# Stick-breaking and dilated attention layer followed by a grouped mixture of experts

A Trainium2 kernel in Tile, and a series of changes to it. Each change is traced through the code, then its result is given.

The kernel turns the input by TensorE transposes, runs eight stick-breaking and eight dilated attention heads, projects them, normalises, and routes each of 256 tokens to two experts of one group of four. Sixteen experts then run in eight pairs: up to `CAP` tokens each are gathered by one-hot matmuls, pass gate, up and down matmuls, and are spread back into `acc`, the last pair's into PSUM sums seeded from it; `overflow` treats experts with more tokens under a runtime `tc.If`. Expert weights stream through a ring of SBUF slots, each refilled by `load_next` when `taken` reports its last row read. PSUM is split into eight banks by tag: three `mm`, two `z`, one `tr`, two `om`. The framework inserts the semaphores and hands out slots, while `tc.manual_schedule` keeps TensorE in code order through the expert pairs.

## The inputs

The reference program's inputs, by name, type and shape:

~~~text
x: float32 [1, 256, 1024]
w_in: float32 [1, 1024, 3072]
g_sb: float32 [1, 512]
g_dil: float32 [1, 512]
w_out: float32 [1, 1024, 1024]
ln1_g: float32 [1, 1024]
ln1_b: float32 [1, 1024]
ln2_g: float32 [1, 1024]
ln2_b: float32 [1, 1024]
rel_bias: float32 [32, 8]
w_router: float32 [1024, 16]
b_router: float32 [16]
w_gate: float32 [1, 16, 1024, 1024]
w_up: float32 [1, 16, 1024, 1024]
w_down: float32 [1, 16, 1024, 1024]
~~~

## The kernel

This version passes the check below.

~~~python
import math
from collections import defaultdict
from contextlib import ExitStack
from functools import partial
import numpy as np
import concourse.bass as bass
import concourse.tile as tile
from concourse import bacc, bass_utils, mybir
from concourse.bass import ds
from concourse._compat import with_exitstack
F32 = mybir.dt.float32
I32 = mybir.dt.int32
AF = mybir.ActivationFunctionType
ALU = mybir.AluOpType
AX = mybir.AxisListType
D = 1024
T = 256
NT = T // 128
DH = 64
HG = 8
NP = HG // 2
NB = 32
MAX_DIST = 2048
PATTERNS = ((128, 1), (512, 4), (2048, 16))
E = 16
GRP = 4
EPG = E // GRP
FF = 1024
CAP = 64
ALPHA = 2.0 ** 0.25
LN_EPS = 1e-5
RMS_EPS = 1e-6
NEG = -1e30
C_ID, C_IOTA, C_EPS, C_N = 0, 128, 192, 194
R_EL, R_GW, R_LT, R_N = 0, 64, 80, 208
A_BD, A_MASK, A_REL, A_N = 0, 128, 512, 896
def constants():
    i = np.arange(128)
    c = np.zeros((128, C_N), np.float32)
    c[:, C_ID:C_ID + 128] = np.eye(128)
    c[:, C_IOTA:C_IOTA + CAP] = np.arange(1, CAP + 1)[None, :]
    c[:, C_EPS] = RMS_EPS
    c[:, C_EPS + 1] = LN_EPS
    r = np.zeros((128, R_N), np.float32)
    e = np.arange(EPG)
    r[:, R_EL:R_EL + 64] = np.tile((e[None, :] < e[:, None]).reshape(-1), GRP)[None, :]
    r[:, R_GW:R_GW + E] = np.repeat(np.arange(GRP, 0, -1), EPG)[None, :]
    r[:, R_LT:R_LT + 128] = i[:, None] < i[None, :]
    a = np.zeros((128, A_N), np.float32)
    a[:, A_BD:A_BD + 128] = (i[:, None] // DH == i[None, :] // DH) / DH
    strict = np.where(i[None, :] < i[:, None], 0.0, NEG)
    a[:, A_MASK:A_MASK + 384] = np.concatenate([strict, np.zeros((128, 128)), strict], 1)
    rel = a[:, A_REL:]
    d = 255 - np.arange(384)
    dp = np.maximum(d, 0)
    exact = NB // 2
    large = exact + (np.log(np.maximum(dp, 1).astype(np.float32) / np.float32(exact))
                     / np.float32(math.log(MAX_DIST / exact)) * (NB - exact)).astype(np.int32)
    bucket = np.where(dp < exact, dp, np.minimum(large, NB - 1))
    rel[bucket, np.arange(384)] = 1.0
    n = sum(((d >= 0) & (d <= w) & (d % r_ == 0)).astype(np.int32) for w, r_ in PATTERNS)
    rel[NB] = np.where(n > 0, np.log(np.maximum(n, 1).astype(np.float64)), NEG)
    return c, r, a
EARLY = 18
LATE = 3
ONCE = 2
W_IN, W_OUT = 12, 4
ALONE, PAIRED = 2, 96
FIRST = 8
LATER = 40
CUT = 128
PIECES = ((4, 4, 4, 4, 4), (4, 4, 4, 4, 2))
LAG = 3
BANKS = {"mm": 3, "z": 2, "tr": 1, "om": 2}
SPARE = 6
@with_exitstack
def trunk(ctx: ExitStack, tc: tile.TileContext, x, w_in, g_sb, g_dil, w_out, ln1_g, ln1_b, ln2_g, ln2_b,
          rel_bias, w_router, b_router, w_gate, w_up, w_down, cst_d, rou_d, att_d, out):
    nc = tc.nc
    x, out = x[0], out[0]
    w_in, w_out = w_in[0], w_out[0]
    w_exp = [w_gate[0], w_up[0], w_down[0]]
    def pool(stack, name, bufs=1, **kw):
        return stack.enter_context(tc.tile_pool(name=name, bufs=bufs, reuse_waits="tile", **kw))
    base = pool(ctx, "base")
    dram = pool(ctx, "dram", space=bass.MemoryType.DRAM)
    ps = pool(ctx, "ps", space=bass.MemoryType.PSUM)
    def bank(name):
        return ps.tile([128, 512], F32, name=name, bufs=BANKS[name])
    def follow(i, after, reason):
        tc.add_manual_dep(i.ins, after.ins.name, mybir.DependencyInfo(mybir.DependencyClass.NoSync,
                                                                      mybir.DependencyReason.DATA), reason=reason)
    late = []
    def slot(i):
        p = base if i < EARLY or i == EARLY + LATE else late[0]
        return p.tile([128, 2, D], F32, name=f"s{i}")
    OT, YS = EARLY + LATE, EARLY + LATE + 1
    def load_win(i, col, parts=(4, 4), between={}):
        src = w_in[:, col:col + 512].rearrange("(j p) f -> p j f", j=8)
        halves = [slot(2 * i + h).rearrange("p a b -> p (a b)").rearrange("p (j f) -> p j f", j=4) for h in range(2)]
        j = 0
        for n in parts:
            if j in between:
                between[j]()
            nc.sync.dma_start(halves[j // 4][:, j % 4:j % 4 + n], src[:, j:j + n])
            j += n
        return lambda j: halves[j // 4][:, j % 4]
    def warm(p, a, n, after=None):
        for i in range(n):
            i = nc.tensor.matmul(p[:, 0:128], a, a, start=True, stop=True)
            if after:
                follow(i, after, "in the wait that comes next")
    xs = base.tile([128, NT, D], F32, name="xs")
    cst = base.tile([128, C_N], F32, name="cst")
    def load_x(t, c):
        nc.sync.dma_start(xs[:, t, c * 512:(c + 1) * 512], x[t * 128:(t + 1) * 128, c * 512:(c + 1) * 512])
    load_x(0, 0)
    nc.scalar.dma_start(cst, cst_d)
    nc.scalar.preload_act_table_set("natural_log_exp_and_others")
    c_vs = load_win(0, 1024, (1, 1, 2, 2, 2), {2: lambda: load_x(0, 1)})
    load_x(1, 0)
    load_x(1, 1)
    ident = cst[:, C_ID:C_ID + 128]
    iota = cst[:, C_IOTA:C_IOTA + CAP]
    eps_rms = cst[:, C_EPS:C_EPS + 1]
    eps_ln = cst[:, C_EPS + 1:C_EPS + 2]
    ln_col = base.tile([128, 2, 8], F32, name="ln_col")
    ln1 = base.tile([128, 2, D], F32, name="ln1")
    pos1 = base.tile([128, NT, E], F32, name="pos1")
    gate = base.tile([128, NT, E], F32, name="gate")
    gate_ov = base.tile([128, NT, E], F32, name="gate_ov")
    cnt_i = base.tile([128, E], I32, name="cnt_i")
    most_i = base.tile([128, 1], I32, name="most_i")
    def picked(pair, t):
        pick = late[0].tile([128, 2, CAP], F32, name=f"pick{t}", bufs=1)
        i = nc.vector.tensor_tensor(pick, iota[:, None, :].to_broadcast([128, 2, CAP]),
                                    pos1[:, t, 2 * pair:2 * pair + 2][:, :, None].to_broadcast([128, 2, CAP]),
                                    op=ALU.is_equal)
        if pair:
            follow(i, turned[-1], "the pair before has been gathered")
        return pick.rearrange("p a b -> p (a b)")
    def gather(xp, t):
        pick = picked(0, t)
        for j in range(8):
            nc.tensor.matmul(xp[j // 4][:, j % 4 * 128:(j % 4 + 1) * 128], xs[:, t, j::8], pick,
                             start=t == 0 and j % 4 == 0, stop=t == NT - 1 and j % 4 == 3, skip_group_check=True)
    def turned_back(dst, src, j):
        return nc.vector.tensor_scalar(dst, src, ln_col[:, 0, j:j + 1], ln_col[:, 1, j:j + 1],
                                       op0=ALU.mult, op1=ALU.add)
    turned = []
    def by_model():
        return late[0].tile([128, 8, 128], F32, name="xg", bufs=1)
    def gathered(xp):
        xg = by_model()
        for j in range(8):
            turned.append(turned_back(xg[:, j], xp[j // 4][:, j % 4 * 128:(j % 4 + 1) * 128], j))
        return xg
    seq = [(e, m, j) for e in range(E) for m in range(3) for j in range(8)]
    starts = [*range(0, ALONE, 2), *range(ALONE + 1, PAIRED, 2), *range(PAIRED, len(seq), 2)]
    todo = [seq[n:n + 1 if n == PAIRED - 1 else n + 2] for n in starts]
    todo[-16:] = todo[-12:-4] + [[(e, 2, 2 * q)] for q in range(4) for e in (E - 2, E - 1)]
    order, rest = [], []
    ring = {}
    def source(e, m):
        return w_exp[m][e].rearrange("(p j) f -> p j f", j=8)
    def load_columns(s, e, q):
        s = s.rearrange("p a b -> p (a b)").rearrange("p (j f) -> p j f", j=8)
        src = source(e, 2)[:, :, q * 256:(q + 1) * 256]
        def part(s, src, lo, hi, n):
            for j in range(0, 8, n):
                nc.sync.dma_start(s[:, j:j + n, lo:hi], src[:, j:j + n, lo:hi])
        split = 256 - CUT if q == 3 else 256
        part(s, src, 0, split, PIECES[e - E][q])
        if e == E - 2:
            rest.append((s, src))
        elif split < 256:
            part(*rest[-1], split, 256, PIECES[0][4])
            part(s, src, split, 256, PIECES[1][4])
        return s
    def load(g, i, s=None):
        s = slot(i) if s is None else s
        e, m, j = g[0]
        if e >= E - 2 and m == 2:
            ring[e, j // 2] = load_columns(s, e, j // 2)
            return
        if len(g) == 2 and g[1] == (e, m, j + 1):
            nc.sync.dma_start(s, source(e, m)[:, j:j + 2])
        else:
            for a, (e, m, j) in enumerate(g):
                nc.sync.dma_start(s[:, a], source(e, m)[:, j])
        for a, row in enumerate(g):
            ring[row] = s[:, a], i if a == len(g) - 1 else None
    def load_next(i):
        if todo:
            load(todo.pop(0), i)
        else:
            order.append(i)
    def taken(row, refill=True):
        i = ring.pop(row)[1]
        if refill and i is not None and i < EARLY + LATE:
            load_next(i)
        return i
    def widened(p, row, xg, i):
        w = ring[row][0].rearrange("p (q c r) -> p c q r", c=2, r=4)
        j = row[2]
        for c in range(2):
            nc.tensor.matmul(p[c * CAP:(c + 1) * CAP], xg[:, j, i * CAP:(i + 1) * CAP], w[:, c],
                             start=j == 0, stop=j == 7)
    def ln_rows(dst, g, b):
        for i, v in enumerate((g, b)):
            nc.scalar.dma_start(dst[0:1, i], v)
            nc.gpsimd.partition_broadcast(dst[:, i], dst[0:1, i])
    with ExitStack() as mix:
        p_o = pool(mix, "p_o", side="right")
        oT = slot(OT).rearrange("p a b -> p (a b)").rearrange("p (n t) -> p n t", n=2 * NP)
        rou = p_o.tile([128, R_N], F32, name="rou")
        wr = p_o.tile([128, 8, E], F32, name="wr")
        br = p_o.tile([128, E], F32, name="br")
        g_row = p_o.tile([3 * HG, 128], F32, name="g_row")
        gT = p_o.tile([128, 3 * HG], F32, name="gT")
        ones = p_o.tile([128, 128], F32, name="ones")
        nc.vector.memset(ones, 1.0)
        warm(bank("tr"), ones, 6)
        with ExitStack() as att:
            sb = pool(att, "p_x", side="right")
            wk = pool(att, "att", 2)
            xT = sb.tile([128, 8, T], F32, name="xT")
            ac = wk.tile([128, A_N], F32, name="ac", bufs=1)
            nc.sync.dma_start(ac, att_d)
            nc.sync.dma_start(g_row[0:4], g_sb.rearrange("o (t p) -> (o t) p", p=128))
            nc.sync.dma_start(g_row[4:8], g_dil.rearrange("o (t p) -> (o t) p", p=128))
            nc.sync.dma_start(g_row[8:16], ln1_g.rearrange("o (t p) -> (o t) p", p=128))
            nc.sync.dma_start(g_row[16:24], ln1_b.rearrange("o (t p) -> (o t) p", p=128))
            rb = wk.tile([128, HG], F32, name="rb", bufs=1)
            nc.gpsimd.memset(rb, 0.0)
            nc.gpsimd.memset(rb[32:33], 1.0)
            nc.sync.dma_start(rb[0:NB], rel_bias)
            c_qs, c_ks = [load_win(i, c) for i, c in ((1, 0), (2, 512))]
            nc.sync.dma_start(wr, w_router.rearrange("(j p) e -> p j e", p=128))
            nc.sync.dma_start(br, bass.AP(tensor=b_router.tensor, offset=b_router.offset, ap=[[0, 128], [1, E]]))
            nc.sync.dma_start(ln_col[:, 0], ln1_g.rearrange("o (p j) -> (o p) j", j=8))
            nc.sync.dma_start(ln_col[:, 1], ln1_b.rearrange("o (p j) -> (o p) j", j=8))
            nc.sync.dma_start(rou, rou_d)
            ln_rows(ln1, ln1_g, ln1_b)
            nc.vector.tensor_scalar(ln1[:, 1], ln1[:, 1], ALPHA, None, op0=ALU.mult)
            c_vd, c_qd, c_kd = [load_win(i, c) for i, c in ((3, 2560), (4, 1536), (5, 2048))]
            wo = []
            for k in range(W_OUT):
                s = slot(W_IN + k)
                nc.sync.dma_start(s, w_out[k * 256:(k + 1) * 256].rearrange("(k p) d -> p k d", p=128))
                wo.append(s)
            def turn_x(t, j4):
                p = bank("mm")
                for j in range(4):
                    d = (j4 * 4 + j) * 128
                    i = nc.tensor.transpose(p[:, j * 128:(j + 1) * 128], xs[:, t, d:d + 128], ident)
                if t == j4 == 0:
                    warm(bank("tr"), ones, 3, i)
                dst = xT[:, j4 * 4:j4 * 4 + 4, t * 128:(t + 1) * 128]
                nc.any.tensor_copy(dst, p.rearrange("p (j k) -> p j k", j=4))
            turns = {(0, 0): (0, 0), (0, 2): (0, 1), (0, 7): (1, 0), (1, 2): (1, 1)}
            def values(w):
                v = sb.tile([128, NT, 512], F32, name="vv", bufs=2)
                for t in range(NT):
                    p = bank("mm")
                    for j in range(8):
                        if w is c_vs and (t, j) in turns:
                            turn_x(*turns[t, j])
                        nc.tensor.matmul(p, xT[:, j, t * 128:(t + 1) * 128], w(j), start=j == 0, stop=j == 7)
                    nc.any.tensor_copy(v[:, t], p)
                return v
            def keyed(w, i, name, scale, back=False):
                p = bank("mm")
                for j in range(8):
                    nc.tensor.matmul(p[:, 0:T], w(j)[:, i * 128:(i + 1) * 128], xT[:, j], start=j == 0, stop=j == 7)
                r = wk.tile([128, T], F32, name=name)
                if scale:
                    src = p[:, 0:T].rearrange("p (t q) -> p t q", t=NT)
                    nc.scalar.activation(r.rearrange("p (t q) -> p t q", t=NT), src[:, :, ::-1] if back else src,
                                         AF.Copy, scale=DH ** -0.5)
                else:
                    nc.vector.tensor_copy(r, p[:, 0:T])
                return r
            def logits(q, k):
                zs = [bank("z")[:, 0:384] for hh in range(2)]
                for lo, hi, kn in ((0, 128, 128), (128, 384, 256)):
                    for hh in range(2):
                        r = slice(hh * DH, (hh + 1) * DH)
                        t = lo // 128
                        nc.tensor.matmul(zs[hh][:, lo:hi], q[r, t * 128:(t + 1) * 128], k[r, 0:kn],
                                         start=True, stop=True)
                return zs
            def transposed(a, back=False):
                p = bank("tr")[:, 0:384]
                for b in range(3):
                    nc.tensor.transpose(p[:, b * 128:(b + 1) * 128], a[:, b * 128:(b + 1) * 128], ident)
                r = wk.tile([128, 384], F32, name="aT")
                src = p.rearrange("p (b q) -> p b q", b=3)
                nc.any.tensor_copy(r.rearrange("p (b q) -> p b q", b=3), src[:, :, ::-1] if back else src)
                return r
            def stick(z):
                zm = wk.tile([128, 384], F32, name="zm")
                nc.vector.tensor_tensor(zm, z, ac[:, A_MASK:A_MASK + 384], op=ALU.add)
                l = wk.tile([128, 384], F32, name="l")
                nc.vector.scalar_tensor_tensor(l, zm, -1.0, zm, op0=ALU.mult, op1=ALU.min)
                nc.scalar.activation(l, l, AF.Exp)
                nc.scalar.activation(l, l, AF.Ln, bias=1.0)
                nc.vector.scalar_tensor_tensor(l, zm, 0.0, l, op0=ALU.max, op1=ALU.add)
                s = wk.tile([128, 384], F32, name="s")
                for lo, hi in ((0, 128), (128, 384)):
                    nc.vector.tensor_tensor_scan(s[:, lo:hi][:, ::-1], l[:, lo:hi][:, ::-1],
                                                 zero.to_broadcast([128, hi - lo]), 0.0, op0=ALU.add, op1=ALU.add)
                nc.vector.tensor_tensor(s, zm, s, op=ALU.subtract)
                nc.scalar.activation(s, s, AF.Exp)
                return transposed(s)
            vec_d = dram.tile([HG, 384], F32, name="vec_d")
            def bias_vector():
                pvec = bank("mm")
                nc.tensor.matmul(pvec[0:HG, 0:384], rb, ac[:, A_REL:A_REL + 384], start=True, stop=True)
                vec = wk.tile([HG, 384], F32, name="vec", bufs=1)
                nc.scalar.copy(vec, pvec[0:HG, 0:384])
                nc.gpsimd.dma_start(vec_d, vec)
                pg = bank("mm")
                nc.tensor.transpose(pg[:, 0:3 * HG], g_row, ident[0:3 * HG, 0:3 * HG])
                nc.vector.tensor_copy(gT, pg[:, 0:3 * HG])
            def bias(h):
                f = wk.tile([128, 256], F32, name="f")
                nc.gpsimd.dma_start(f, bass.AP(tensor=vec_d.tensor, offset=vec_d.offset + h * 384,
                                               ap=[[1, 128], [1, 256]]))
                return f
            def dilated(z, f):
                st = wk.tile([128, 6], F32, name="st")
                l = wk.tile([128, 384], F32, name="l")
                s = wk.tile([128, 384], F32, name="s")
                spans = ((0, 128), (128, 384))
                for t, (lo, hi) in enumerate(spans):
                    nc.vector.tensor_tensor_reduce(l[:, lo:hi], z[:, lo:hi], f[:, 256 - (hi - lo):], 1.0, -3e38,
                                                   ALU.add, ALU.max, st[:, t:t + 1])
                nc.vector.tensor_scalar(st[:, 0:2], st[:, 0:2], -1.0, None, op0=ALU.mult)
                for t, (lo, hi) in enumerate(spans):
                    nc.scalar.activation(s[:, lo:hi], l[:, lo:hi], AF.Exp, bias=st[:, t:t + 1],
                                         accum_out=st[:, 2 + t:3 + t])
                nc.vector.reciprocal(st[:, 4:6], st[:, 2:4])
                for t, (lo, hi) in enumerate(spans):
                    nc.vector.tensor_scalar(s[:, lo:hi], s[:, lo:hi], st[:, 4 + t:5 + t], None, op0=ALU.mult)
                return transposed(s, True)
            zero = wk.tile([128, 1], F32, name="zero", bufs=1)
            nc.gpsimd.memset(zero, 0.0)
            def group(w_q, w_k, w_v, dil):
                v = values(w_v)
                for i in range(NP):
                    if not dil and i == 0:
                        bias_vector()
                    q = keyed(w_q, i, "q", True, dil)
                    k = keyed(w_k, i, "k", False)
                    fs = [bias(2 * i + hh) for hh in range(2)] if dil else None
                    zs = logits(q, k)
                    o = bank("om")
                    for hh in range(2):
                        h = 2 * i + hh
                        a = dilated(zs[hh], fs[hh]) if dil else stick(zs[hh])
                        c = slice(h * DH, (h + 1) * DH)
                        r = slice(hh * DH, (hh + 1) * DH)
                        nc.tensor.matmul(o[r, 0:T], v[:, 0, c], a[:, 0:256], start=True, stop=False)
                        nc.tensor.matmul(o[r, 128:T], v[:, 1, c], a[:, 256:384], start=False, stop=True)
                    sq = wk.tile([128, T], F32, name="sq", bufs=1)
                    nc.scalar.activation(sq, o[:, 0:T], AF.Square)
                    m = bank("om")
                    nc.tensor.matmul(m[:, 0:T], ac[:, A_BD:A_BD + 128], sq, start=True, stop=True)
                    rs = wk.tile([128, T], F32, name="rs", bufs=1)
                    nc.scalar.activation(rs, m[:, 0:T], AF.Ln, bias=eps_rms)
                    nc.scalar.activation(rs, rs, AF.Exp, scale=-0.5)
                    n = i + (NP if dil else 0)
                    nc.vector.scalar_tensor_tensor(oT[:, n], o[:, 0:T], gT[:, n:n + 1], rs, op0=ALU.mult, op1=ALU.mult)
            group(c_qs, c_ks, c_vs, False)
            group(c_qd, c_kd, c_vd, True)
        late.append(pool(ctx, "late"))
        first = [todo.pop(FIRST) for _ in range(ONCE)]
        for i in range(W_IN + W_OUT, EARLY):
            load_next(i)
        for i in range(W_IN):
            load_next(i)
        load(first[0], YS)
        for i in range(LATE):
            load_next(EARLY + i)
        wk = pool(mix, "post", 2, side="right")
        load(seq[ALONE:ALONE + 1], None, wk.tile([128, 1, D], F32, name="one", bufs=1))
        wg = wk.tile([128, 8, E], F32, name="wg", bufs=1)
        sums = wk.tile([128, 2, E], F32, name="sums", bufs=1)
        for i, w in enumerate((wg, wr)):
            nc.vector.tensor_tensor(w, wr, gT[:, HG * (i + 1):HG * (i + 2)][:, :, None].to_broadcast([128, 8, E]),
                                    op=ALU.mult)
            nc.vector.tensor_reduce(sums[:, i], w.rearrange("p j e -> p e j"), axis=AX.X, op=ALU.add)
        lp = bank("om")
        nc.tensor.matmul(lp[:, 0:2 * E], ones, sums.rearrange("p a e -> p (a e)"), start=True, stop=True)
        nc.vector.tensor_copy(sums[:, 0], lp[:, 0:E])
        nc.vector.tensor_tensor(sums[:, 1], br, lp[:, E:2 * E], op=ALU.add)
        parts = [[(0, 512), (512, 1024)], [(0, 512), (512, 896), (896, 1024)]]
        pr = [[bank("z" if lo > 512 * (1 - t) else "mm") for lo, hi in parts[t]] for t in range(NT)]
        def project(t, n, ks):
            lo, hi = parts[t][n]
            for k in ks:
                nc.tensor.matmul(pr[t][n][:, 0:hi - lo], oT[:, k, t * 128:(t + 1) * 128],
                                 wo[k // 2][:, k % 2, lo:hi], start=k == 0, stop=k == 7)
        def small(name, *shape):
            return wk.tile([128, *shape], F32, name=name)
        for t in range(NT):
            for n in range(len(parts[t])):
                project(t, n, range(0, 4))
        for i in range(W_OUT // 2):
            load_next(W_IN + i)
        hots = small("hot", NT, E)
        for t in range(NT):
            st = wk.tile([128, 3, 6], F32, name="bst")
            mv = wk.tile([128, 4], F32, name="mv")
            nT = by_model()
            lp = bank("om")
            def land(n):
                s = xs[:, t, slice(*parts[t][n])]
                nc.vector.scalar_tensor_tensor(s, s, ALPHA, pr[t][n][:, 0:parts[t][n][1] - parts[t][n][0]],
                                               op0=ALU.mult, op1=ALU.add)
                nc.vector.bn_stats(st[:, n], s)
            def turn(n, p):
                lo, hi = parts[t][n]
                for j in range(lo, hi, 128):
                    nc.tensor.transpose(p[:, j - lo:j - lo + 128], xs[:, t, j:j + 128], ident)
                nc.scalar.copy(nT[:, lo // 128:hi // 128], p[:, 0:hi - lo].rearrange("p (j c) -> p j c", c=128))
            def route(n):
                for j in range(parts[t][n][0] // 128, parts[t][n][1] // 128):
                    nc.tensor.matmul(lp[:, 0:E], nT[:, j], wg[:, j], start=j == 0, stop=j == 7)
            last = len(parts[t]) - 1
            for n in range(last):
                project(t, n, range(4, 8))
            land(0)
            turn(0, bank("tr"))
            project(t, last, range(4, 8))
            for n in range(1, last + 1):
                land(n)
                turn(n, bank("z" if n < last else "tr"))
            for n in range(last + 1):
                route(n)
            if t == NT - 1:
                load(first[1], OT)
                for i in range(W_OUT // 2, W_OUT):
                    load_next(W_IN + i)
            nc.vector.bn_aggr(mv[:, 0:2], st[:, 0:len(parts[t])].rearrange("p a b -> p (a b)"))
            rs = mv[:, 2:3]
            nc.scalar.activation(rs, mv[:, 1:2], AF.Ln, bias=eps_ln)
            nc.scalar.activation(rs, rs, AF.Exp, scale=-0.5)
            nc.vector.scalar_tensor_tensor(mv[:, 3:4], mv[:, 0:1], -1.0, rs, op0=ALU.mult, op1=ALU.mult)
            z = small("lg", E)
            p = small("p", E)
            st = small("rst", 5)
            nc.vector.scalar_tensor_tensor(z, sums[:, 0], mv[:, 3:4], sums[:, 1], op0=ALU.mult, op1=ALU.add)
            nc.vector.scalar_tensor_tensor(z, lp[:, 0:E], rs, z, op0=ALU.mult, op1=ALU.add)
            nc.vector.tensor_reduce(st[:, 0:1], z, axis=AX.X, op=ALU.max, negate=True)
            last_exp = nc.scalar.activation(p, z, AF.Exp, bias=st[:, 0:1])
            nc.scalar.activation(xs[:, t], xs[:, t], AF.Identity, scale=rs, bias=mv[:, 3:4])
            pe = p.rearrange("p (g e) -> p g e", g=GRP)
            ze = z.rearrange("p (g e) -> p g e", g=GRP)
            other = ze[:, :, None, :].to_broadcast([128, GRP, EPG, EPG])
            own = ze[:, :, :, None].to_broadcast([128, GRP, EPG, EPG])
            cmp = small("cmp", E, 2, EPG)
            ties = cmp[:, :, 1].rearrange("p (g a) b -> p g a b", g=GRP)
            before = rou[:, R_EL:R_EL + 64].rearrange("p (g a b) -> p g a b", g=GRP, a=EPG)
            nc.vector.tensor_tensor(ties, other, own, op=ALU.is_equal)
            nc.vector.tensor_tensor(cmp[:, :, 0].rearrange("p (g a) b -> p g a b", g=GRP), other, own, op=ALU.is_gt)
            nc.vector.tensor_tensor(ties, ties, before, op=ALU.mult)
            rank = small("rank", GRP, EPG)
            nc.vector.tensor_reduce(rank.rearrange("p g e -> p (g e)"), cmp.rearrange("p e a b -> p e (a b)"),
                                    axis=AX.X, op=ALU.add)
            top = small("top", GRP, EPG)
            nc.vector.scalar_tensor_tensor(top, rank, 1.5, pe, op0=ALU.is_lt, op1=ALU.mult)
            two = small("two", E)
            nc.vector.tensor_scalar(two, rank.rearrange("p g e -> p (g e)"), 1.5, None, op0=ALU.is_lt)
            gs = small("gs", 2, GRP)
            nc.vector.tensor_reduce(gs[:, 0], top, axis=AX.X, op=ALU.add)
            nc.vector.tensor_reduce(st[:, 1:2], gs[:, 0], axis=AX.X, op=ALU.max)
            nc.vector.scalar_tensor_tensor(gs[:, 1], gs[:, 0], st[:, 1:2], rou[:, R_GW:R_GW + E:EPG],
                                           op0=ALU.is_ge, op1=ALU.mult)
            nc.vector.tensor_reduce(st[:, 2:3], gs[:, 1], axis=AX.X, op=ALU.max)
            hot = hots[:, t]
            nc.vector.scalar_tensor_tensor(hot, rou[:, R_GW:R_GW + E], st[:, 2:3], two,
                                           op0=ALU.is_equal, op1=ALU.mult)
            pp = bank("om")
            for b in range(t):
                nc.tensor.matmul(pp[:, 0:E], ones, hots[:, b], start=b == 0, stop=False)
            nc.tensor.matmul(pp[:, 0:E], rou[:, R_LT:R_LT + 128], hot, start=t == 0, stop=True)
            nc.vector.scalar_tensor_tensor(pos1[:, t], pp[:, 0:E], 1.0, hot, op0=ALU.add, op1=ALU.mult)
            if t == 0:
                xp = [bank("mm") for j4 in range(2)]
            if t:
                gather(xp, t)
            with tc.high_priority(offset=-LATER):
                if not t:
                    gather(xp, t)
                nc.vector.scalar_tensor_tensor(gate[:, t], p, 1.0, hot, op0=ALU.mult, op1=ALU.mult,
                                               accum_out=st[:, 3:4])
                nc.vector.reciprocal(st[:, 4:5], st[:, 3:4])
                nc.vector.tensor_scalar(gate[:, t], gate[:, t], st[:, 4:5], None, op0=ALU.mult)
                nc.vector.scalar_tensor_tensor(gate_ov[:, t], pos1[:, t], CAP + 0.5, gate[:, t],
                                               op0=ALU.is_gt, op1=ALU.mult)
        xg = gathered(xp)
        with tc.high_priority(offset=-LATER):
            pp = bank("om")
            for t in range(NT):
                nc.tensor.matmul(pp[:, 0:E], ones, hots[:, t], start=t == 0, stop=t == NT - 1)
            nc.vector.tensor_copy(cnt_i, pp[:, 0:E])
            mostf = small("mostf", 1)
            nc.vector.tensor_reduce(mostf, pp[:, 0:E], axis=AX.X, op=ALU.max)
            nc.vector.tensor_copy(most_i, mostf)
            warm(bank("z"), ident, 5)
        gate0 = bank("mm")
        for row in seq[:ALONE + 1]:
            widened(gate0, row, xg, 0)
            taken(row)
    wk = pool(ctx, "exp", side="right")
    def table(name, after):
        follow(nc.scalar.preload_act_table_set(name), after, "one function set after another")
    table("silu_and_others", last_exp)
    most = nc.values_load(most_i[0:1, 0:1], min_val=0, max_val=T)
    held, fin = [], []
    acc = ys2 = last_silu = None
    toks = [slice(t * 128, (t + 1) * 128) for t in range(NT)]
    def quarters(v, c):
        return v.rearrange("p (h c f) -> p c h f", h=2, c=2)[:, c]
    def both(p):
        return p.rearrange("p (h f) -> p h f", h=2)
    class Gather:
        def __init__(self, pair):
            self.pair = pair
            self.pick = [None] * NT
            self.xp = [None, None]
            self.xt = [None, None]
            self.xg = None
        def rows(self, c, t):
            if self.pick[t] is None:
                self.pick[t] = picked(self.pair, t)
            if not t:
                self.xp[c] = bank("z")
            nc.tensor.matmul(self.xp[c], self.pick[t], xs[:, t, c * 512:(c + 1) * 512], start=t == 0, stop=t == NT - 1)
            if t == NT - 1:
                nc.scalar.copy(ys2[:, 1, c * 512:(c + 1) * 512], self.xp[c])
        def turn(self, h):
            if not h:
                self.xg = by_model()
            p = bank("z")
            for j in range(4 * h, 4 * h + 4):
                nc.tensor.transpose(p[:, j % 4 * 128:(j % 4 + 1) * 128], ys2[:, 1, j::8], ident)
            for j in range(4 * h, 4 * h + 4):
                turned.append(turned_back(self.xg[:, j], p[:, j % 4 * 128:(j % 4 + 1) * 128], j))
    backs = {}
    def put_back(pair):
        p = bank("z")
        for t in range(NT):
            wp = wk.tile([128, 2, CAP], F32, name=f"wp{t}", bufs=1)
            for i in range(2):
                e = 2 * pair + i
                nc.vector.tensor_scalar(wp[:, i], iota, pos1[:, t, e:e + 1], gate[:, t, e:e + 1],
                                        op0=ALU.is_equal, op1=ALU.mult)
            nc.tensor.transpose(p[:, t * 128:(t + 1) * 128], wp.rearrange("p a b -> p (a b)"), ident)
        backs[pair] = wk.tile([128, T], F32, name="back", bufs=1)
        nc.any.tensor_copy(backs[pair], p[:, 0:T])
    def spread(pair, t, c):
        p = bank("om")
        nc.tensor.matmul(p, backs[pair][:, toks[t]], ys2[:, 0, c * 512:(c + 1) * 512], start=True, stop=True)
        a = acc[:, t, c * 512:(c + 1) * 512]
        nc.vector.tensor_tensor(a, a, p, op=ALU.add)
    def residual():
        nonlocal acc
        acc = slot(OT)
        for t in range(NT):
            nc.vector.scalar_tensor_tensor(acc[:, t], xs[:, t], ALPHA, ln1[:, 0], op0=ALU.mult, op1=ALU.mult)
            nc.gpsimd.tensor_tensor(acc[:, t], acc[:, t], ln1[:, 1], op=ALU.add)
    def settle(t, c):
        if not c:
            fin.append([bank(("om", "z")[t]) for _ in range(2)])
        nc.tensor.matmul(both(fin[t][c]), ident, quarters(acc[:, t], c), start=True, stop=False,
                         skip_group_check=True)
    def expert(e, xg, others):
        nonlocal last_silu, ys2
        i = e % 2
        def other(*place):
            for f in others.pop(place, ()):
                f()
        gu = []
        for m in range(2):
            p = gate0 if e == m == 0 else bank("mm")
            for j in range(ALONE + 1 if e == m == 0 else 0, 8):
                other("gu"[m], j)
                widened(p, (e, m, j), xg, i)
                hold = e == SPARE and m == 0 and j < 6
                s = taken((e, m, j), not hold)
                if hold and s is not None:
                    held.append(s)
            gu.append(p)
        h = wk.tile([128, 512], F32, name="h", bufs=1)
        last_silu = nc.scalar.activation(h, gu[0], AF.Silu)
        other("t", 0)
        p = bank("mm")
        hT = wk.tile([128, 4, 2, CAP], F32, name="hT", bufs=2)
        for rs in (range(0, 2), range(2, 4)):
            a, b = (v.rearrange("p (q r) -> p q r", r=4)[:, :, rs[0]:rs[0] + 2] for v in (h, gu[1]))
            nc.vector.tensor_tensor(a, a, b, op=ALU.mult)
            for r in rs:
                nc.tensor.transpose(p[:, r * 128:(r + 1) * 128], h[:, r::4], ident)
            nc.scalar.copy(hT[:, rs[0]:rs[0] + 2].rearrange("p r c s -> p (r c s)"),
                           p[:, rs[0] * 128:rs[0] * 128 + 256])
        if e < E - 2:
            y = bank("tr")
            for j in range(8):
                other("d", j)
                w = ring[e, 2, j][0]
                for c in range(2):
                    nc.tensor.matmul(y[c * CAP:(c + 1) * CAP], hT[:, j % 4, j // 4], w[:, c * 512:(c + 1) * 512],
                                     start=j == 0, stop=j == 7)
                taken((e, 2, j))
            if e == 0:
                ys2 = slot(YS)
                residual()
            for c in range(2):
                nc.any.tensor_copy(ys2[i * CAP:(i + 1) * CAP, 0, c * 512:(c + 1) * 512], y[c * CAP:(c + 1) * CAP])
        assert not others, others
        return hT
    def pairs(first, end):
        nonlocal xg
        for pair in range(first, end):
            a, b = defaultdict(list), defaultdict(list)
            if pair > first:
                for n, (t, c) in enumerate((t, c) for t in range(NT) for c in range(2)):
                    a["g", 2 + n].append(partial(spread, pair - 1, t, c))
            a["u", 2].append(partial(put_back, pair))
            if pair < E // 2 - 1:
                nxt = Gather(pair + 1)
                if pair:
                    a["t", 0].append(partial(nxt.rows, 0, 0))
                else:
                    b["g", 4].append(partial(nxt.rows, 0, 0))
                b["u", 0].append(partial(nxt.rows, 0, 1))
                b["u", 4].append(partial(nxt.rows, 1, 0))
                b["t", 0].append(partial(nxt.rows, 1, 1))
                b["d", 3].append(partial(nxt.turn, 0))
                b["d", 4].append(partial(nxt.turn, 1))
            else:
                a["t", 0].append(partial(settle, 0, 0))
                b["g", 4].append(partial(settle, 0, 1))
                b["u", 0].append(partial(settle, 1, 0))
                b["t", 0].append(partial(settle, 1, 1))
            hTs = [expert(2 * pair + i, xg, o) for i, o in enumerate((a, b))]
            if pair < E // 2 - 1:
                xg = nxt.xg
        if end < E // 2:
            for t in range(NT):
                for c in range(2):
                    spread(end - 1, t, c)
        return hTs
    with tc.manual_schedule(engines={mybir.EngineType.PE}):
        pairs(0, SPARE // 2 + 1)
    overflow(tc, most, held, slot, bank, xs, ident, turned_back, cnt_i, gate_ov, w_exp, acc)
    for i in held:
        load_next(i)
    with tc.manual_schedule(engines={mybir.EngineType.PE}):
        hTs = pairs(SPARE // 2 + 1, E // 2)
    back = backs[E // 2 - 1]
    ln2, last = slot(order.pop(0)), slot(order.pop(0))
    ln_rows(ln2, ln2_g, ln2_b)
    table("natural_log_exp_and_others", last_silu)
    edges = [0, 256, 512, 768, D - CUT, D]
    chunks = list(zip(edges, edges[1:]))
    st = [wk.tile([128, len(chunks), 6], F32, name="bst", bufs=2) for t in range(NT)]
    def land(n, after):
        lo, hi = chunks[n]
        for t in range(NT):
            p = fin[t][lo // 256 % 2][:, lo // 512 * 256 + lo % 256:][:, 0:hi - lo]
            i = nc.tensor.matmul(p, back[:, toks[t]], last[:, 0, lo:hi], start=False, stop=True,
                                 skip_group_check=True)
            follow(i, after, "the rows are on their way meanwhile")
            nc.vector.bn_stats(st[t][:, n], p)
        return i
    for n, (lo, hi) in enumerate(chunks):
        y = bank("mm")[:, 0:hi - lo]
        for step in range(8 + LAG):
            for c, j in ((0, step), (1, step - LAG)):
                if not 0 <= j < 8:
                    continue
                w = ring[E - 2 + c, lo // 256][:, j, lo % 256:][:, 0:hi - lo]
                i = nc.tensor.matmul(y[c * CAP:(c + 1) * CAP], hTs[c][:, j % 4, j // 4], w, start=j == 0, stop=j == 7)
                if n and step == LAG and c == 0:
                    follow(i, landed, "the rows before land first")
            if n and step == LAG - 1:
                landed = land(n - 1, i)
        nc.scalar.copy(last[:, 0, lo:hi], y)
    land(len(chunks) - 1, i)
    mvs = [wk.tile([128, 4], F32, name="mv", bufs=2) for t in range(NT)]
    for mv, s in zip(mvs, st):
        stats = nc.vector.bn_aggr(mv[:, 0:2], s.rearrange("p a b -> p (a b)"))
        nc.scalar.activation(mv[:, 2:3], mv[:, 1:2], AF.Ln, bias=eps_ln)
        nc.scalar.activation(mv[:, 2:3], mv[:, 2:3], AF.Exp, scale=-0.5)
        nc.vector.scalar_tensor_tensor(mv[:, 3:4], mv[:, 0:1], -1.0, mv[:, 2:3], op0=ALU.mult, op1=ALU.mult)
    for t, c in ((0, 0), (1, 1), (0, 1), (1, 0)):
        s, g, b, o = (quarters(v, c) for v in (acc[:, t], ln2[:, 0], ln2[:, 1], out[toks[t]]))
        f = both(fin[t][c])
        mv = mvs[t]
        if t == c == 1:
            nc.scalar.activation(s, f, AF.Identity, scale=mv[:, 2:3], bias=mv[:, 3:4])
        for h in ((slice(0, 1), slice(1, 2)) if t else (slice(0, 2),)):
            if t == c == 1:
                nc.gpsimd.tensor_tensor(s[:, h], s[:, h], g[:, h], op=ALU.mult)
                nc.gpsimd.tensor_tensor(s[:, h], s[:, h], b[:, h], op=ALU.add)
            else:
                i = nc.vector.scalar_tensor_tensor(s[:, h], f[:, h], mv[:, 0:1], g[:, h],
                                                   op0=ALU.subtract, op1=ALU.mult)
                if t == c == 0:
                    follow(i, stats, "all deviations first")
                nc.vector.scalar_tensor_tensor(s[:, h], s[:, h], mv[:, 2:3], b[:, h], op0=ALU.mult, op1=ALU.add)
            (nc.scalar if t == c == 1 else nc.sync).dma_start(o[:, h], s[:, h])
def overflow(tc, most, slots, slot, bank, xs, ident, turned_back, cnt_i, gate_ov, w_exp, acc):
    nc = tc.nc
    with tc.If(most > CAP):
        xo = slot(slots[0]).rearrange("p a b -> p (a b)").rearrange("p (j t) -> p j t", j=8)
        wgu = slot(slots[1]).rearrange("p a b -> p (a b)").rearrange("p (m j f) -> p m j f", m=2, j=8)
        wd = slot(slots[2])
        for t in range(NT):
            for j in range(8):
                p = bank("z")
                nc.tensor.transpose(p[:, 0:128], xs[:, t, j::8], ident)
                turned_back(xo[:, j, t * 128:(t + 1) * 128], p[:, 0:128], j)
        with tc.For_i(0, E) as e:
            n = nc.values_load(cnt_i[0:1, ds(e, 1)], min_val=0, max_val=T)
            with tc.If(n > CAP):
                py = [[bank("om") for c in range(2)], [bank("tr"), bank("z")]]
                for f in range(8):
                    for m in range(2):
                        src = w_exp[m][ds(e, 1)].rearrange("o (p j) f -> p (o j) f", j=8)
                        nc.gpsimd.dma_start(wgu[:, m], src[:, :, f * 128:(f + 1) * 128])
                    src = w_exp[2][ds(e, 1)].rearrange("o (k p) f -> p (o k) f", p=128)
                    nc.gpsimd.dma_start(wd[:, 0], src[:, f])
                    pgu = []
                    for m in range(2):
                        p = bank("mm")[:, 0:T]
                        for j in range(8):
                            nc.tensor.matmul(p, wgu[:, m, j], xo[:, j], start=j == 0, stop=j == 7)
                        pgu.append(p)
                    hT = wd[:, 1, 0:T]
                    nc.scalar.activation(hT, pgu[0], AF.Silu)
                    nc.vector.tensor_tensor(hT, hT, pgu[1], op=ALU.mult)
                    for t in range(NT):
                        for c in range(2):
                            nc.tensor.matmul(py[t][c], hT[:, t * 128:(t + 1) * 128], wd[:, 0, c * 512:(c + 1) * 512],
                                             start=f == 0, stop=f == 7)
                for t in range(NT):
                    for c in range(2):
                        a = acc[:, t, c * 512:(c + 1) * 512]
                        nc.vector.scalar_tensor_tensor(a, py[t][c], gate_ov[:, t, ds(e, 1)], a,
                                                       op0=ALU.mult, op1=ALU.add)
_INS = ["x", "w_in", "g_sb", "g_dil", "w_out", "ln1_g", "ln1_b", "ln2_g", "ln2_b", "rel_bias", "w_router",
        "b_router", "w_gate", "w_up", "w_down"]
def kernel(**inputs):
    nc = bacc.Bacc("TRN2", target_bir_lowering=False, num_devices=1, dynamic_dma_scratch_size=4096)
    arrays, args = {}, []
    data = [(n, np.ascontiguousarray(inputs[n])) for n in _INS] + list(zip(("cst", "rou", "att"), constants()))
    for name, a in data:
        arrays[f"in_{name}_dram"] = a
        args.append(nc.dram_tensor(f"in_{name}_dram", a.shape, mybir.dt.from_np(a.dtype), kind="ExternalInput").ap())
    args.append(nc.dram_tensor("out_0_dram", (1, T, D), F32, kind="ExternalOutput").ap())
    with tile.TileContext(nc) as tc:
        trunk(tc, *args)
    r = bass_utils.run_bass_kernel_spmd(nc, [arrays], core_ids=[0])
    return r.results[0]["out_0_dram"]
~~~

## The check

Each version is built for the chip and then run in the instruction-level simulator with its race detector on. The run must end, and the outputs must be finite and agree with the reference within bounds. A version can fail by a data race (a PSUM bank conflict among them), a semaphore race, a deadlock, NaN or inf, wrong values, a read of memory that it has not written, or a refusal by the build. The simulator fills memory that was never written with NaN and refuses most reads of bytes that still belong to an earlier tile. Tile gives a tile its slot at its first write; tiles of one tag take their slots in the order in which the code first writes them, while other ready work may be reordered; a deadlock over slots is found when the kernel is built.

## Change 1, to the kernel above

~~~diff
--- before.py
+++ after.py
@@ -622,11 +622,15 @@
                 nc.any.tensor_copy(ys2[i * CAP:(i + 1) * CAP, 0, c * 512:(c + 1) * 512], y[c * CAP:(c + 1) * CAP])
         assert not others, others
         return hT
-    def pairs(first, end):
+    def general():
+        overflow(tc, most, held, slot, bank, xs, ident, turned_back, cnt_i, gate_ov, w_exp, acc)
+        for i in held:
+            load_next(i)
+    def pairs():
         nonlocal xg
-        for pair in range(first, end):
+        for pair in range(E // 2):
             a, b = defaultdict(list), defaultdict(list)
-            if pair > first:
+            if pair:
                 for n, (t, c) in enumerate((t, c) for t in range(NT) for c in range(2)):
                     a["g", 2 + n].append(partial(spread, pair - 1, t, c))
             a["u", 2].append(partial(put_back, pair))
@@ -646,21 +650,14 @@
                 b["g", 4].append(partial(settle, 0, 1))
                 b["u", 0].append(partial(settle, 1, 0))
                 b["t", 0].append(partial(settle, 1, 1))
+            if pair == SPARE // 2:
+                b["g", 6].append(general)
             hTs = [expert(2 * pair + i, xg, o) for i, o in enumerate((a, b))]
             if pair < E // 2 - 1:
                 xg = nxt.xg
-        if end < E // 2:
-            for t in range(NT):
-                for c in range(2):
-                    spread(end - 1, t, c)
         return hTs
     with tc.manual_schedule(engines={mybir.EngineType.PE}):
-        pairs(0, SPARE // 2 + 1)
-    overflow(tc, most, held, slot, bank, xs, ident, turned_back, cnt_i, gate_ov, w_exp, acc)
-    for i in held:
-        load_next(i)
-    with tc.manual_schedule(engines={mybir.EngineType.PE}):
-        hTs = pairs(SPARE // 2 + 1, E // 2)
+        hTs = pairs()
     back = backs[E // 2 - 1]
     ln2, last = slot(order.pop(0)), slot(order.pop(0))
     ln_rows(ln2, ln2_g, ln2_b)
@@ -716,7 +713,7 @@
             (nc.scalar if t == c == 1 else nc.sync).dma_start(o[:, h], s[:, h])
 def overflow(tc, most, slots, slot, bank, xs, ident, turned_back, cnt_i, gate_ov, w_exp, acc):
     nc = tc.nc
-    with tc.If(most > CAP):
+    with tc.If(most > CAP, preferred_fallthrough_block=False):
         xo = slot(slots[0]).rearrange("p a b -> p (a b)").rearrange("p (j t) -> p j t", j=8)
         wgu = slot(slots[1]).rearrange("p a b -> p (a b)").rearrange("p (m j f) -> p m j f", m=2, j=8)
         wd = slot(slots[2])
~~~

The change merges the two `pairs` runs into one and calls `overflow` and the `held` reloads from `general`, amid the gate matmuls of pair `SPARE // 2`'s second expert, with another branch layout. Two things are to be checked: whether `overflow` can get its `z` and `mm` banks while `xp[0]` and the gate sum hold theirs open, and whether the `tc.If` keeps its place and dependencies inside the manual PE schedule.

In pair 3, `rows(0, 0)` at `a["t", 0]` opens `xp[0]` in one of the two `z` slots. Its second matmul, `rows(0, 1)`, stands at `b["u", 0]`, and only the `nc.scalar.copy` after that empties the bank. `general` stands at `b["g", 6]`, between the two. The body of the `tc.If` makes 16 transposes, each into a new `bank("z")`, which go round both slots. The `tc.If` is scheduled as one unit, so it starts only when both are free; one is.

Its place closes the circle. The call now lies inside `manual_schedule` on PE, so the block stays between rows 5 and 6 of expert 7's gate. The block waits for `xp[0]`'s slot; that slot waits for `rows(0, 1)`; `rows(0, 1)` waits in PE order for the block. Pair 4's `wp0` and `wp1` then never reach their transposes, pair 5's wait for those single slots, and ring slots are not refilled.

A second fault is `gu[0]`: it holds one of three `mm` slots until the Silu behind row 7, and the body's 16 `mm` tiles use all three.

Verdict: it deadlocks.

Result: the version deadlocked.

~~~text
DeadlockException: Deadlock detected!
Tile wp0_2681 (needed by I-2682, InstTensorScalarPtr from kernel.py::559) is waiting for a slot of tag 'wp0' (without tag= or offset=, a tile's tag is its name) of pool 'exp' (bufs=1); all of that tag's slots are held by wp0_2449.
Tile wp1_2685 (needed by I-2686, InstTensorScalarPtr from kernel.py::559) is waiting for a slot of tag 'wp1' (without tag= or offset=, a tile's tag is its name) of pool 'exp' (bufs=1); all of that tag's slots are held by wp1_2453.
Tile z_2002 (needed by I-1998, BassTileConditionalBlock from kernel.py::716) is waiting for a slot of tag 'z' (without tag= or offset=, a tile's tag is its name) of pool 'ps' (bufs=2); only 1 of that tag's slots is held (by z_1940), but this control-flow block can't start until as many are free as its body uses.
[cut]
~~~

## Change 2, to the kernel above

~~~diff
--- before.py
+++ after.py
@@ -208,7 +208,7 @@
                              start=j == 0, stop=j == 7)
     def ln_rows(dst, g, b):
         for i, v in enumerate((g, b)):
-            nc.scalar.dma_start(dst[0:1, i], v)
+            nc.gpsimd.dma_start(dst[0:1, i], v)
             nc.gpsimd.partition_broadcast(dst[:, i], dst[0:1, i])
     with ExitStack() as mix:
         p_o = pool(mix, "p_o", side="right")
@@ -296,8 +296,8 @@
                     nc.tensor.transpose(p[:, b * 128:(b + 1) * 128], a[:, b * 128:(b + 1) * 128], ident)
                 r = wk.tile([128, 384], F32, name="aT")
                 src = p.rearrange("p (b q) -> p b q", b=3)
-                nc.any.tensor_copy(r.rearrange("p (b q) -> p b q", b=3), src[:, :, ::-1] if back else src)
-                return r
+                i = nc.scalar.copy(r.rearrange("p (b q) -> p b q", b=3), src[:, :, ::-1] if back else src)
+                return r, i
             def stick(z):
                 zm = wk.tile([128, 384], F32, name="zm")
                 nc.vector.tensor_tensor(zm, z, ac[:, A_MASK:A_MASK + 384], op=ALU.add)
@@ -356,13 +356,14 @@
                     fs = [bias(2 * i + hh) for hh in range(2)] if dil else None
                     zs = logits(q, k)
                     o = bank("om")
-                    for hh in range(2):
-                        h = 2 * i + hh
-                        a = dilated(zs[hh], fs[hh]) if dil else stick(zs[hh])
-                        c = slice(h * DH, (h + 1) * DH)
-                        r = slice(hh * DH, (hh + 1) * DH)
-                        nc.tensor.matmul(o[r, 0:T], v[:, 0, c], a[:, 0:256], start=True, stop=False)
-                        nc.tensor.matmul(o[r, 128:T], v[:, 1, c], a[:, 256:384], start=False, stop=True)
+                    heads = [dilated(zs[hh], fs[hh]) if dil else stick(zs[hh]) for hh in range(2)]
+                    for n, keys in enumerate((slice(0, 256), slice(256, 384))):
+                        for hh, (a, _) in enumerate(heads):
+                            c = slice((2 * i + hh) * DH, (2 * i + hh + 1) * DH)
+                            mm = nc.tensor.matmul(o[hh * DH:(hh + 1) * DH, n * 128:T], v[:, n, c], a[:, keys],
+                                                  start=not n, stop=bool(n))
+                            if not hh and not n:
+                                follow(mm, heads[1][1], "side by side with the other head's")
                     sq = wk.tile([128, T], F32, name="sq", bufs=1)
                     nc.scalar.activation(sq, o[:, 0:T], AF.Square)
                     m = bank("om")
@@ -485,7 +486,7 @@
             pp = bank("om")
             for b in range(t):
                 nc.tensor.matmul(pp[:, 0:E], ones, hots[:, b], start=b == 0, stop=False)
-            nc.tensor.matmul(pp[:, 0:E], rou[:, R_LT:R_LT + 128], hot, start=t == 0, stop=True)
+            placed = nc.tensor.matmul(pp[:, 0:E], rou[:, R_LT:R_LT + 128], hot, start=t == 0, stop=True)
             nc.vector.scalar_tensor_tensor(pos1[:, t], pp[:, 0:E], 1.0, hot, op0=ALU.add, op1=ALU.mult)
             if t == 0:
                 xp = [bank("mm") for j4 in range(2)]
@@ -504,12 +505,13 @@
         with tc.high_priority(offset=-LATER):
             pp = bank("om")
             for t in range(NT):
-                nc.tensor.matmul(pp[:, 0:E], ones, hots[:, t], start=t == 0, stop=t == NT - 1)
+                i = nc.tensor.matmul(pp[:, 0:E], ones, hots[:, t], start=t == 0, stop=t == NT - 1)
+                follow(i, placed, "the places first")
             nc.vector.tensor_copy(cnt_i, pp[:, 0:E])
             mostf = small("mostf", 1)
             nc.vector.tensor_reduce(mostf, pp[:, 0:E], axis=AX.X, op=ALU.max)
             nc.vector.tensor_copy(most_i, mostf)
-            warm(bank("z"), ident, 5)
+            warm(bank("z"), ident, 3, placed)
         gate0 = bank("mm")
         for row in seq[:ALONE + 1]:
             widened(gate0, row, xg, 0)
@@ -597,9 +599,8 @@
         h = wk.tile([128, 512], F32, name="h", bufs=1)
         last_silu = nc.scalar.activation(h, gu[0], AF.Silu)
         other("t", 0)
-        p = bank("mm")
         hT = wk.tile([128, 4, 2, CAP], F32, name="hT", bufs=2)
-        for rs in (range(0, 2), range(2, 4)):
+        for rs, p in ((range(0, 2), bank("mm")), (range(2, 4), bank("om" if e < E - 2 else "tr"))):
             a, b = (v.rearrange("p (q r) -> p q r", r=4)[:, :, rs[0]:rs[0] + 2] for v in (h, gu[1]))
             nc.vector.tensor_tensor(a, a, b, op=ALU.mult)
             for r in rs:
~~~

The change computes both heads' weights before their interleaved value matmuls, fixes the copy out of `transposed` to ScalarE, adds scheduling edges, moves `ln_rows` loads to GpSimd, and splits the `hT` transposes over two banks. Two things are to be checked: whether the second `hT` half finds an `om` or `tr` bank that nothing later in PE order must release, and whether the two heads' accumulation groups in `o` leave each other's partial sums intact.

For `e < E - 2` the second half goes to `om`, two slots. Its other users in `pairs` are `spread`, whose single matmul is emptied by a VectorE add, and `settle`. The half itself is emptied by `nc.scalar.copy` into `hT`, whose two slots were last read by earlier experts. `settle(0, 0)` takes one `om` slot in expert 14 and `settle(0, 1)` the other in expert 15, and `fin[0]` keeps both to the end; experts 14 and 15 use `tr` instead. No `y` is made there, so the one `tr` slot passes from expert 13's `y`, emptied by its copies, to expert 14's half and then, after its copy, to expert 15's. No release waits for later TensorE work.

In `o`, head 0 writes partitions 0 to 63 and head 1 partitions 64 to 127: quadrants 0, 1 and 2, 3. The Trainium skill ("PSUM — Partial Sum Buffer") states that `first_mm` clears bits only in the bank and quadrants written. Head 1's `start=not n` thus leaves head 0's bits set, and each `n = 1` matmul adds to its own columns 128 to 255. `aT` has two slots, so both heads' weights fit; the edge on the value matmul waits for a copy that needs no value matmul of this pair, and the edges to `placed` wait for a matmul that needs neither the count nor the warm-up.

Verdict: it passes the check.

Result: the version passed the check.

## Change 3, to the kernel above

~~~diff
--- before.py
+++ after.py
@@ -597,9 +597,8 @@
         h = wk.tile([128, 512], F32, name="h", bufs=1)
         last_silu = nc.scalar.activation(h, gu[0], AF.Silu)
         other("t", 0)
-        p = bank("mm")
         hT = wk.tile([128, 4, 2, CAP], F32, name="hT", bufs=2)
-        for rs in (range(0, 2), range(2, 4)):
+        for rs, p in ((range(0, 2), bank("mm")), (range(2, 4), bank("om" if e < E - 2 else "tr"))):
             a, b = (v.rearrange("p (q r) -> p q r", r=4)[:, :, rs[0]:rs[0] + 2] for v in (h, gu[1]))
             nc.vector.tensor_tensor(a, a, b, op=ALU.mult)
             for r in rs:
@@ -622,11 +621,15 @@
                 nc.any.tensor_copy(ys2[i * CAP:(i + 1) * CAP, 0, c * 512:(c + 1) * 512], y[c * CAP:(c + 1) * CAP])
         assert not others, others
         return hT
-    def pairs(first, end):
+    def general():
+        overflow(tc, most, held, slot, bank, xs, ident, turned_back, cnt_i, gate_ov, w_exp, acc)
+        for i in held:
+            load_next(i)
+    def pairs():
         nonlocal xg
-        for pair in range(first, end):
+        for pair in range(E // 2):
             a, b = defaultdict(list), defaultdict(list)
-            if pair > first:
+            if pair:
                 for n, (t, c) in enumerate((t, c) for t in range(NT) for c in range(2)):
                     a["g", 2 + n].append(partial(spread, pair - 1, t, c))
             a["u", 2].append(partial(put_back, pair))
@@ -646,21 +649,14 @@
                 b["g", 4].append(partial(settle, 0, 1))
                 b["u", 0].append(partial(settle, 1, 0))
                 b["t", 0].append(partial(settle, 1, 1))
+            if pair == SPARE // 2:
+                b["g", 6].append(general)
             hTs = [expert(2 * pair + i, xg, o) for i, o in enumerate((a, b))]
             if pair < E // 2 - 1:
                 xg = nxt.xg
-        if end < E // 2:
-            for t in range(NT):
-                for c in range(2):
-                    spread(end - 1, t, c)
         return hTs
     with tc.manual_schedule(engines={mybir.EngineType.PE}):
-        pairs(0, SPARE // 2 + 1)
-    overflow(tc, most, held, slot, bank, xs, ident, turned_back, cnt_i, gate_ov, w_exp, acc)
-    for i in held:
-        load_next(i)
-    with tc.manual_schedule(engines={mybir.EngineType.PE}):
-        hTs = pairs(SPARE // 2 + 1, E // 2)
+        hTs = pairs()
     back = backs[E // 2 - 1]
     ln2, last = slot(order.pop(0)), slot(order.pop(0))
     ln_rows(ln2, ln2_g, ln2_b)
@@ -716,7 +712,7 @@
             (nc.scalar if t == c == 1 else nc.sync).dma_start(o[:, h], s[:, h])
 def overflow(tc, most, slots, slot, bank, xs, ident, turned_back, cnt_i, gate_ov, w_exp, acc):
     nc = tc.nc
-    with tc.If(most > CAP):
+    with tc.If(most > CAP, preferred_fallthrough_block=False):
         xo = slot(slots[0]).rearrange("p a b -> p (a b)").rearrange("p (j t) -> p j t", j=8)
         wgu = slot(slots[1]).rearrange("p a b -> p (a b)").rearrange("p (m j f) -> p m j f", m=2, j=8)
         wd = slot(slots[2])
~~~

The change puts the second half of the `hT` transposes in an `om` or `tr` bank, merges the two `pairs` runs, and calls `overflow` and the `held` reloads from `general` amid the gate matmuls of pair `SPARE // 2`'s second expert. Two things are to be checked: whether `overflow` gets its banks while `xp[0]` and `gu[0]` are open, and whether `om` and `tr` are free for `hT` beside `spread`, `settle` and `y`.

When `general` runs at `b["g", 6]` of pair 3, two sums are open. `rows(0, 0)` has started `xp[0]` in `z` at `a["t", 0]`, and its closing `rows(0, 1)` stands at `b["u", 0]`; `gu[0]` has rows 0 to 5 of 8. The `tc.If` is scheduled as one unit and needs the slots of its whole body at once. Its `2 * 8` transposes, each into a fresh `z` tile, come first and use both `z` slots; one is held. `xp[0]` is emptied by the copy after `rows(0, 1)`, which `manual_schedule` keeps behind the block on PE, and the block waits for `xp[0]`. The circle is closed. Pair 4's `wp0` and `wp1` stay untransposed, so pair 5's find no slot. `gu[0]` in `mm` closes a second circle, since the body's 16 `mm` tiles use all three slots.

`om` and `tr` are not at fault. `spread`'s adds and the copy into `hT` empty `om` at once; `settle` keeps one `om` slot from expert 14 on and the other from expert 15 on, where `hT` uses `tr` and no `y` exists. The kernel stops at the block in expert 7.

Verdict: it deadlocks.

Result: the version deadlocked.

~~~text
DeadlockException: Deadlock detected!
Tile wp0_2691 (needed by I-2692, InstTensorScalarPtr from kernel.py::559) is waiting for a slot of tag 'wp0' (without tag= or offset=, a tile's tag is its name) of pool 'exp' (bufs=1); all of that tag's slots are held by wp0_2457.
Tile wp1_2695 (needed by I-2696, InstTensorScalarPtr from kernel.py::559) is waiting for a slot of tag 'wp1' (without tag= or offset=, a tile's tag is its name) of pool 'exp' (bufs=1); all of that tag's slots are held by wp1_2461.
Tile z_2009 (needed by I-2005, BassTileConditionalBlock from kernel.py::715) is waiting for a slot of tag 'z' (without tag= or offset=, a tile's tag is its name) of pool 'ps' (bufs=2); only 1 of that tag's slots is held (by z_1946), but this control-flow block can't start until as many are free as its body uses.
[cut]
~~~
